# A change to a kernel

A Trainium2 kernel in raw Bass. Each change is traced through the code before it is run; then its result is given, and at the end why.

## The inputs

From the reference program:

~~~python
D_MODEL = 1024
BATCH = 1
SEQ = 512
DEPTH = 1
DEC_BATCH = 8
DEC_SEQ = 1
PAST_LEN = 2048
PAGE_SIZE = 128
MIX_WIDTH = D_MODEL
HEAD_DIM = 64
ATTN_WIDTH = MIX_WIDTH // 2
N_Q_HEADS = ATTN_WIDTH // HEAD_DIM
N_KV_HEADS = 2
GQA_GROUP = N_Q_HEADS // N_KV_HEADS
KV_WIDTH = N_KV_HEADS * HEAD_DIM
WINDOW = 128
GM_WIDTH = MIX_WIDTH - ATTN_WIDTH
GM_GROUPS = 4
GM_DIM = GM_WIDTH // GM_GROUPS
CHUNK = 128
D_FF = 2816
PLE_DIM = 256
IN_COLS = ATTN_WIDTH + 2 * KV_WIDTH + 2 * GM_WIDTH
SPLITS = (ATTN_WIDTH, ATTN_WIDTH + KV_WIDTH, ATTN_WIDTH + 2 * KV_WIDTH,
          ATTN_WIDTH + 2 * KV_WIDTH + GM_WIDTH)
RMS_EPS = 1e-6
LN_EPS = 1e-5
ATTN_SCALE = HEAD_DIM ** -0.5
kernel_name = "hymba_swa_sink_gmlp_macaron_step"
_drawn_inputs = setup_inputs
def setup_inputs(seed: int = 0) -> dict:
    key = jax.random.key(seed)
    ks = iter(jax.random.split(key, 40))
    f32 = jnp.float32
    L, D, F = DEPTH, D_MODEL, D_FF
    def nrm(shape, scale):
        return jax.random.normal(next(ks), shape, f32) * scale
    def gain(shape):
        return 1.0 + nrm(shape, 0.05)
    return {
        "x_prompt": nrm((BATCH, SEQ, D), 1.0),
        "x_sample": nrm((DEC_BATCH, DEC_SEQ, D), 1.0),
        "cache_k_win": nrm((L, DEC_BATCH, WINDOW, N_KV_HEADS, HEAD_DIM), 1.0),
        "cache_v_win": nrm((L, DEC_BATCH, WINDOW, N_KV_HEADS, HEAD_DIM), 1.0),
        "p_prompt": nrm((L, BATCH, SEQ, PLE_DIM), 1.0),
        "p_sample": nrm((L, DEC_BATCH, DEC_SEQ, PLE_DIM), 1.0),
        "g_ffn1": gain((L, D)),
        "w1_ffn1": nrm((L, D, F), D ** -0.5),
        "w3_ffn1": nrm((L, D, F), D ** -0.5),
        "w2_ffn1": nrm((L, F, D), F ** -0.5),
        "g_mix": gain((L, D)),
        "w_in": nrm((L, D, IN_COLS), D ** -0.5),
        "b_in": nrm((L, IN_COLS), 0.02),
        "attn_sinks": nrm((L, N_Q_HEADS), 0.5),
        "gm_ln_g": gain((L, GM_WIDTH)),
        "gm_ln_b": nrm((L, GM_WIDTH), 0.02),
        "gm_w_s": nrm((L, GM_GROUPS, CHUNK, CHUNK), CHUNK ** -0.5),
        "gm_b_s": 1.0 + nrm((L, GM_GROUPS, CHUNK), 0.1),
        "w_out": nrm((L, MIX_WIDTH, D), MIX_WIDTH ** -0.5),
        "b_out": nrm((L, D), 0.02),
        "g_ffn2": gain((L, D)),
        "w1_ffn2": nrm((L, D, F), D ** -0.5),
        "w3_ffn2": nrm((L, D, F), D ** -0.5),
        "w2_ffn2": nrm((L, F, D), F ** -0.5),
        "g_ple": gain((L, D)),
        "w_ple_gate": nrm((L, D, D), D ** -0.5),
        "w_ple_proj": nrm((L, PLE_DIM, D), PLE_DIM ** -0.5),
        "g_final": gain((D,)),
    }
def setup_inputs(seed=0):
    import zlib
    import numpy as np
    out = dict(_drawn_inputs(seed))
    spreads = {}
    factors = {'attn_sinks': 8.0, 'gm_ln_b': 2.855, 'b_out': 3.337, 'g_ffn2': 3.458, 'g_ple': 169.957}
    for name, (base, spread) in spreads.items():
        noise = np.random.default_rng([zlib.crc32(name.encode()), seed]).standard_normal(out[name].shape)
        drawn = base * np.exp(spread * noise) if base else spread * noise
        out[name] = __import__('jax').numpy.asarray(drawn.astype(out[name].dtype))
    for name, factor in factors.items():
        out[name] = (out[name] * factor).astype(out[name].dtype)
    return out
~~~

## The kernel

This version passes the check below. Parts that the changes do not touch are left out, as marked.

~~~python
import collections
from contextlib import ExitStack
import concourse.bass as bass
from concourse import mybir
F32 = mybir.dt.float32
F32R = mybir.dt.float32r
I32 = mybir.dt.int32
ALU = mybir.AluOpType
ACT = mybir.ActivationFunctionType
AX_X = mybir.AxisListType.X
P = 128
D, FF, PLE = 1024, 2816, 256
TP, TS = 512, 8
T = TP + TS
HALF = T // 2
NB = TP // P
KD, KF, KP = D // P, FF // P, PLE // P
HD, NQ, NKV, GQ = 64, 8, 2, 4
GM, GG = 512, 4
W = 128
RMS_EPS, LN_EPS = 1e-6, 1e-5
SCALE = HD ** -0.5
NEG = -1.0e30
GELU_C = 0.7978845608028654
GELU_K = 0.044715 ** 0.5
RSQRT_SEED = 1597463007.0
IN_ORDER = ("k", "v", "g0", "q0", "g1", "q1", "g2", "q2", "g3", "q3", "u0", "u1", "u2", "u3")
IN_PAIR = (0, 1, 2, 0, 1, 0, 1, 0, 1, 0, 1, 0, 1, 0)
STAT_BANK = (None, 7, 7, 7, 0)
Y_PAIR = (3, 2, 0, 1, 1)
ITEM_UNIT = (4, 5, 6, 7, 8, 9, 10, 11)
C_BOUT, C_Q, C_K, C_V, C_U, C_G, C_FIN, C_LNG, C_LNB, N_COLS = 32, 40, 44, 45, 46, 50, 54, 62, 66, 70
Q = HALF
N_IN = 14
SLOT_CELL = (1, 3, 5, 8, 10, 12)
MIX_SLOTS = (3, 2, 0, 1)
LAST_SLOTS = (5, 0, 1, 2, 3, 4)
CELL = {"a22": 0, "a11": 1, "a12": 2, "s1": 3, "s3": 4, "s2": 5, "s4": 6}
B11, B21, B22, U1, T3, U2, T4 = range(7)
XO_ORDER = (B11, U1, U2, B21, B22, T3, T4)
PRODUCT = {1: ("a11", B11, 0, True), 5: ("s1", U1, 2, True), 4: ("a22", T4, 0, False), 6: ("s2", U2, 0, False),
           2: ("a12", B21, 1, True), 3: ("s4", B22, 2, False), 7: ("s3", T3, 0, False)}
UNIT_SIDE = (1, 0, 1, 0, 0, 1, 0, 1, 0, 1, 1, 0, 1, 0, 0, 1, 0, 1)
STD_PAIR = (0, 1, 2, 0, 1, 2, 0, 3)
LAST_DOWN_BANKS = ((6, 1), (0, 1), (2, 2), (6, 1), (0, 1), (2, 1), (0, 1), (2, 1))
CHUNKS = ((0, 1, 2), (3, 4, 5), (6, 7), (8, 9, 10))
GROUPS = ((0, 1), (2, 3, 4), (5, 6, 7))
LAST_GROUPS = ((0, 1, 2), (3, 4, 5), (6, 7))
N_STD = 8
N_UNIT = 18
UNIT_STEPS = ("w_sum13", "w_hi_a", "w_sum24", "w_hi_13", "w_lo_a", "w_hi_24", "w_lo_13", "w_hi_22", "w_lo_24",
              "w_lo_22")
def ffn_loads():
    loads = [("up", (0, 1, 2)), ("up", (3, 4, 5)), ("up", (6, 7))]
    chunk = 0
    for p in range(2, KF // 2):
        loads += [("unit", 2 * p - 4), ("unit", 2 * p - 3)]
        if p in (3, 6, 8, 10):
            loads += [("down", chunk, ms) for ms in (LAST_GROUPS if chunk == 3 else GROUPS)]
            chunk += 1
    return loads
# ... lines 62 to 64 left out
    def prep(i):
        if i >= len(loads):
            return [("w", "next", r) for r in range(3)]
        kind, *arg = loads[i]
        if kind == "unit":
            return [(name, arg[0]) for name in UNIT_STEPS]
        if kind == "up":
            return [("w", "up", n) for n in arg[0]]
        return [("w", "down", arg[0], m) for m in arg[1]]
# ... lines 74 to 156 left out
def last_keys(s):
    if s == 0:
        return [("in", u) for u in range(N_IN)]
    return [("gate", 0), ("proj", 0), ("proj", 1)] + [("gate", m) for m in range(1, KD)]
# ... lines 161 to 176 left out
        for key in (last_keys(0) + [("out", m) for m in range(KD)] if s == 0 else last_keys(1)):
# ... lines 178 to 180 left out
    cell, slot, free, raw, index = {}, {}, {}, {}, {}
    def tile(key, s_, parts=1):
        c = SLOT_CELL[s_]
        slot[key], cell[key] = s_, c
        free[key] = max(used[c], used[c + 1])
        used[c] = used[c + 1] = done[key]
        arrived[s_] += 16 * parts
        raw[key] = arrived[s_]
        index[key] = len(index)
# ... lines 190 to 245 left out
    def put(u, k, *stages):
        extra[(u, k)] = list(stages) + extra.get((u, k), [])
# ... lines 248 to 271 left out
def hybrid_decoder_layer(nc, a, o):
    steps = mixer_steps()
    ffn = ffn_steps()
    done, cell, slot, free, raw, index = weight_plan(ffn)
    with ExitStack() as ctx:
        def sb(name, shape, dt=F32, scope=ctx):
            return scope.enter_context(nc.sbuf_tensor(name, shape, dt))
        def skip(scope, nbytes, name):
            sb(name, [P, nbytes // 4], scope=scope)
        def sem(name):
            return ctx.enter_context(nc.semaphore(name))
# ... lines 283 to 294 left out
        rs = sb("rs", [P, 8])
        rs_i = sb("rs_i", [P, 8], I32)
        rs_t = sb("rs_t", [P, 8])
        W_CELL, XO = 512 * 4, 7 * 4 * Q * 4
# ... lines 299 to 301 left out
                w_raw = sb("w_raw", [P, 14, 512], scope=under)
# ... lines 303 to 313 left out
        W_END = 28 * W_CELL + 2 * 4096
# ... lines 315 to 329 left out
            gv_rows = sb("gv_rows", [P, 2, GM], scope=s)
# ... lines 331 to 334 left out
            g_rows = sb("g_rows", [P, NB + 1, GM], scope=s)
            k_t = sb("k_t", [P, T], scope=s)
            v_t = sb("v_t", [P, T], scope=s)
            ws_t = sb("ws_t", [P, GG, P], scope=s)
            bs_all = sb("bs_all", [P, GG, P], scope=s)
            lng = sb("lng", [P, GM], scope=s)
            lnb = sb("lnb", [P, GM], scope=s)
# ... lines 342 to 348 left out
            sp = sb("sp", [P, T], scope=s)
# ... lines 350 to 358 left out
            mv = sb("mv", [P, NB + 1, 2], scope=s)
            w00 = sb("w00", [TS, GG], scope=s)
            w00_diag = sb("w00_diag", [TS, GG, TS], scope=s)
            s_sink = sb("s_sink", [64, 1], scope=s)
            s_st = sb("s_st", [64, 8], scope=s)
            q_diag = sb("q_diag", [P, TS, NQ], scope=s)
            qk_new = sb("qk_new", [P, TS, NQ], scope=s)
            s_keys = sb("s_keys", [P, 64], scope=s)
            s_pv = sb("s_pv", [P, TS, NQ], scope=s)
            s_o = sb("s_o", [P, TS, NQ], scope=s)
        with ExitStack() as s:
            skip(s, W_END + 2 * KD * T * 4, "skip_last")
            p_rows = sb("p_rows", [P, NB, PLE], scope=s)
            ps_rows = sb("ps_rows", [P, PLE], scope=s)
            p_t = sb("p_t", [P, KP, T], scope=s)
            p_hi = sb("p_hi", [P, KP, T], F32R, s)
            p_lo = sb("p_lo", [P, KP, T], F32R, s)
# ... lines 376 to 381 left out
        ps = ctx.enter_context(nc.psum_tensor("ps", [P, 8, 512], F32))
        raw_in = [sem(f"raw_in{i}") for i in range(10)]
        w_hi_ready, w_lo_ready = sem("w_hi_ready"), sem("w_lo_ready")
# ... lines 385 to 399 left out
        a_ready, tanh_ready = sem("a_ready"), sem("tanh_ready")
        ab_ready, ab_scaled = sem("ab_ready"), sem("ab_scaled")
        h_ready, h_hi_ready, h_lo_ready = sem("h_ready"), sem("h_hi_ready"), sem("h_lo_ready")
        w_summed, unit_hi, unit_lo, unit_lo22 = sem("w_summed"), sem("unit_hi"), sem("unit_lo"), sem("unit_lo22")
        snapped, combined, c21_done = sem("snapped"), sem("combined"), sem("c21_done")
        gate_made, x_added = sem("gate_made"), sem("x_added")
        w_negated, down_lo = sem("w_negated"), sem("down_lo")
        lo_in = [sem(f"lo_in{i}") for i in range(2)]
        xn_made, xo_summed = sem("xn_made"), sem("xo_summed")
        xo_hi_ready, xo_lo_ready = sem("xo_hi_ready"), sem("xo_lo_ready")
        mix_in = sem("mix_in")
        cache_in, ws_in = sem("cache_in"), sem("ws_in")
        mask_ready = sem("mask_ready")
        z_scaled, z_done = sem("z_scaled"), sem("z_done")
        gelu_sq, gelu_arg, gelu_tanh = sem("gelu_sq"), sem("gelu_arg"), sem("gelu_tanh")
        gelu_done = sem("gelu_done")
        cache_turned, cache_taken = sem("cache_turned"), sem("cache_taken")
        ws_turned, ws_taken, ws_ready = sem("ws_turned"), sem("ws_taken"), sem("ws_ready")
        g_turned, g_taken = sem("g_turned"), sem("g_taken")
        kv_turned, kv_taken = sem("kv_turned"), sem("kv_taken")
        ws_summed, bs_ready = sem("ws_summed"), sem("bs_ready")
        g_centred, g_gained, g_normed = sem("g_centred"), sem("g_gained"), sem("g_normed")
        scored, masked, max_ready = sem("scored"), sem("masked"), sem("max_ready")
        exp_done, sum_ready = sem("exp_done"), sem("sum_ready")
        probs_turned = sem("probs_turned")
        probs_taken = sem("probs_taken")
        o_made, o_taken = sem("o_made"), sem("o_taken")
        o_turned, o_hi, o_lo = sem("o_turned"), sem("o_hi"), sem("o_lo")
        spatial_made, spatial_taken = sem("spatial_made"), sem("spatial_taken")
        gm_ready, gm_hi, gm_lo = sem("gm_ready"), sem("gm_hi"), sem("gm_lo")
# ... lines 430 to 443 left out
        out_done = sem("out_done")
        def pair(i, width=HALF):
            return ps[:, 2 * i:2 * i + 2, 0:width]
        def keys(bp, r):
            return 2 * W if bp or r else W
        def halves(ap):
            return ap.rearrange("p (h t) -> p h t", h=2)
        def col(c):
            return cols[:, c:c + 1]
        def w_at(t, key):
            c = cell[key]
            width = 2 * len(CHUNKS[key[2]]) * P if key[0] == "down" else KD * P
            return t[:, c:c + 2, :].rearrange("p a c -> p (a c)")[:, 0:width]
        def w_cells(t, s, j, name, n=1):
            c = cell[("unit", s, j)] + CELL[name]
            return t[:, c:c + n, :].rearrange("p a c -> p (a c)")
        def xo_at(t, op):
            return t[:, op, :, :].rearrange("p k t -> p (k t)")
        def flat(ap):
            return ap.rearrange("p a t -> p (a t)")
        def banks(first, step):
            return ps[:, first:first + step + 1:step, 0:HALF]
        def down_banks(c, m):
            if c == 3:
                return LAST_DOWN_BANKS[m]
            return ((6, 1), (3 - 3 * UNIT_SIDE[(3, 9, 13)[c]], 1))[m % 2]
        down_index = {key: i for i, key in enumerate(key for key in index if key[0] == "down")}
        summed = [("up", 0, n) for n in range(2, N_STD)] + [("up", 1, n) for n in range(3, N_STD)]
        by_pool = {key: i for i, key in enumerate(key for key in index if key[0] != "down" and key not in summed)}
        def lo_wait(eng, key):
            if key in by_pool:
                eng.wait_ge(w_lo_ready, by_pool[key] + 1)
            elif key in down_index:
                eng.wait_ge(down_lo, down_index[key] + 1)
            else:
                i = summed.index(key)
                eng.wait_ge(lo_in[i % 2], 16 * (i // 2 + 1))
        def std_key(s, arg):
            kind, *rest = arg
            if kind == "next":
                return last_keys(s)[rest[0]]
            return (kind, s, *rest)
# ... lines 486 to 495 left out
            def slot_free(key):
                if free[key]:
                    sp_.wait_ge(unit_done, free[key])
            def load(key, src):
                slot_free(key)
                kn = src.shape[1]
                dst = w_at(w_raw, key).rearrange("p (k c) -> p k c", k=kn)
                sp_.dma_start(dst, src).then_inc(raw_in[slot[key]], 16)
# ... lines 504 to 579 left out
        def _(act):
            def split_hi(key):
                act.wait_ge(raw_in[slot[key]], raw[key])
                nc.scalar.activation(w_at(wh, key), w_at(w_raw, key), ACT.Copy).then_inc(w_hi_ready, 1)
                if key in summed:
                    act.wait_ge(w_hi_ready, index[key] + 1)
                    nc.scalar.activation(w_at(wl, key), w_at(wh, key).bitcast(F32), ACT.Copy,
                                         scale=-1.0).then_inc(w_negated, 1)
            def x_hi(stat, m):
                act.wait_ge(sq_added, 9 * stat + m - 8)
                act.wait_ge(x_ready, 8 * stat + m - 7)
                nc.scalar.activation(xg[stat][0][:, m, :], x[:, m, :], ACT.Copy,
                                     scale=col(8 * stat + m)).then_inc(xg_hi_ready, 1)
                nc.scalar.activation(sq[:], x[:, m, :], ACT.Square).then_inc(sq_made, 1)
            def spread(stat):
                act.wait_ge(stat_spread, stat + 1)
                nc.scalar.activation(rstd[:, 0:TP], ps[:, 6, :], ACT.Copy).then_inc(rstd_ready, 1)
                nc.scalar.activation(rstd[:, TP:T], ps[:, 7, 8:8 + TS], ACT.Copy).then_inc(rstd_ready, 1)
# ... lines 598 to 743 left out
            for kind, *arg in steps:
# ... lines 745 to 773 left out
                elif kind == "gelu_mid":
                    act.wait_ge(gelu_arg, n_gelu)
                    nc.scalar.activation(tb, tb, ACT.Tanh, scale=GELU_C).then_inc(gelu_tanh, 1)
                elif kind == "g_turn":
                    g, bank = arg[0], 4
# ... lines 779 to 783 left out
                elif kind == "kv_turn":
# ... lines 785 to 791 left out
                    act.dma_start(o["v_win_prompt"][0, 0].rearrange("w h d -> w (h d)"), v_rows[:, NB - 1, :]
                                  ).then_inc(out_done, 16)
                    act.dma_start(o["k_win_prompt"][0, 0].rearrange("w h d -> w (h d)"), k_rows[:, 0, :]
                                  ).then_inc(out_done, 16)
                    act.dma_start(o["v_win_sample"][0, :, W - 1].rearrange("b h d -> b (h d)"), v_rows[0:TS, NB, :]
                                  ).then_inc(out_done, 16)
                    act.dma_start(o["k_win_sample"][0, :, W - 1].rearrange("b h d -> b (h d)"), k_rows[0:TS, 1, :]
                                  ).then_inc(out_done, 16)
                elif kind == "soft":
                    i = arg[0]
# ... lines 802 to 808 left out
                elif kind == "p_turn":
# ... lines 810 to 812 left out
                    nc.scalar.activation(probs_t[:, b, :, 0:kn, :],
                                         ps[:, 6, :].rearrange("p (c k q) -> p c k q", c=NKV, k=2)[:, :, 0:kn, :],
                                         ACT.Copy).then_inc(probs_taken, 1)
                elif kind == "o_turn":
                    i = arg[0]
                    act.wait_ge(o_turned, i + 1)
                    nc.scalar.activation(mix_hi[:, i // 2, 256 * (i % 2):256 * (i % 2) + 256], ps[:, 7, 256:512],
                                         ACT.Copy).then_inc(o_hi, 1)
                elif kind == "spatial" and arg[0] >= 2:
                    b = arg[0] - 2
                    act.wait_ge(g_normed, b + 1)
                    if b == 0:
                        act.dma_start(o["gm_v_prompt"][0, 0], gv_rows[:, b, :]).then_inc(out_done, 16)
                    else:
                        act.dma_start(o["gm_v_sample"][0].rearrange("b t c -> (b t) c"), gv_rows[0:TS, b, :]
                                      ).then_inc(out_done, 16)
                elif kind == "gm":
                    g = arg[0]
                    act.wait_ge(gm_ready, g + 1)
                    nc.scalar.activation(mix_hi[:, 4 + g, :], sp[:], ACT.Copy, scale=0.5).then_inc(gm_hi, 1)
                elif kind == "s_softmax":
                    act.wait_ge(s_max, 1)
# ... lines 835 to 841 left out
                        nc.scalar.activation(mix_hi[part, 0:4, TP:T],
                                             s_o[part, :, c * GQ:(c + 1) * GQ].rearrange("p s j -> p j s"),
                                             ACT.Copy).then_inc(s_hi, 1)
            for m in range(KD):
                split_hi(mix_keys[N_IN + m + 3])
                x_hi(2, m)
            act.wait_ge(out_done, 16 * 8)
            ffn_stage(1)
            act.wait_ge(p_ready, KP)
            nc.scalar.activation(p_hi[:], p_t[:], ACT.Copy).then_inc(pple_hi, 1)
            for key in last_keys(1)[3:6]:
                split_hi(key)
            spread(3)
            for m in range(KD):
# ... lines 856 to 859 left out
                act.wait_ge(z_ready, m + 1)
                nc.scalar.activation(tb, ta, ACT.Tanh, scale=0.5).then_inc(gate_ready, 1)
                act.wait_ge(sq_added, 28 + m)
                act.wait_ge(x_ready, 24 + m + 1)
# ... lines 864 to 868 left out
            for b in (1, 3):
                act.wait_ge(y_turned, b + 2)
                for h in range(2):
                    nc.scalar.activation(y[:, b, h * 512:(h + 1) * 512], ps[:, 2 * Y_PAIR[b] + h, :],
                                         ACT.Copy, scale=rs[:, b:b + 1]).then_inc(y_ready[b], 1)
        @block.gpsimd
        def _(pool):
            def split_lo(key):
                if key[0] == "down":
                    return
                if key in summed:
                    _, s, n = key
                    i = summed.index(key)
                    pool.wait_ge(w_negated, i + 1)
                    if i > 1:
                        pool.wait_ge(lo_in[i % 2], 16 * (i // 2))
                    pool.dma_start(w_at(wl, key).rearrange("p (k c) -> p k c", k=KD),
                                   w_dram[up_names[s][n % 2]][:, :, n // 2 * P:n // 2 * P + P],
                                   accum_op=ALU.add).then_inc(lo_in[i % 2], 16)
                    return
                pool.wait_ge(w_hi_ready, index[key] + 1)
                nc.gpsimd.tensor_tensor(w_at(wl, key), w_at(w_raw, key), w_at(wh, key).bitcast(F32),
                                        ALU.subtract).then_inc(w_lo_ready, 1)
            def clear_ssq(stat):
                if stat > 1:
                    pool.wait_ge(stat_summed, stat - 1)
                nc.gpsimd.memset(ssq[:], 0.0).then_inc(sq_added, 1)
            def add_square(stat, m):
                pool.wait_ge(sq_added, 9 * stat - 8)
                pool.wait_ge(sq_made, 8 * stat + m - 7)
                nc.gpsimd.tensor_tensor(ssq[:], ssq[:], sq[:], ALU.add).then_inc(sq_added, 1)
            def ffn_stage(s):
                for kind, *arg in ffn:
                    if kind == "w":
                        split_lo(std_key(s, arg))
                    elif kind == "w_lo_22":
                        j, = arg
                        g = N_UNIT * s + j
                        pool.wait_ge(unit_hi, 4 * g + 4)
                        nc.gpsimd.tensor_tensor(w_cells(wl, s, j, "a22"), w_a2[:, g % 2, 512:1024],
                                                w_cells(wh, s, j, "a22").bitcast(F32),
                                                ALU.subtract).then_inc(unit_lo22, 1)
                    elif kind == "h_lo" and 0 < arg[0] < 10:
                        p, = arg
                        k = 2 * p % KD
                        pool.wait_ge(h_hi_ready, 11 * s + p + 1)
                        nc.gpsimd.tensor_tensor(flat(h_lo[:, k:k + 2, :]), flat(abuf[:, p % 2, :, :]),
                                                flat(h_hi[:, k:k + 2, :]).bitcast(F32),
                                                ALU.subtract).then_inc(h_lo_ready, 1)
                    elif kind == "x_add" and arg[0] == 3:
                        if arg[1] == 0:
                            clear_ssq(2 * s + 1)
                        add_square(2 * s + 1, arg[1])
            nc.gpsimd.memset(ident[:], 0.0).then_inc(consts_ready, 1)
            nc.gpsimd.memset(ones[:], 1.0).then_inc(consts_ready, 1)
            nc.gpsimd.memset(var[:], 1.0).then_inc(consts_ready, 1)
            pool.wait_ge(consts_ready, 3)
            nc.gpsimd.affine_select(out=ident[:], in_=ident[:], compare_op=ALU.not_equal, fill=1.0, base=0,
                                    pattern=[[-1, P]], channel_multiplier=1).then_inc(consts_ready, 1)
# ... lines 928 to 930 left out
            clear_ssq(2)
            pool.wait_ge(unit_done, done[("down", 0, 3, KD - 1)])
            nc.gpsimd.memset(mask[:], 0.0).then_inc(mask_ready, 1)
            nc.gpsimd.memset(q_diag[:], 0.0).then_inc(s_diag_clear, 1)
            pool.wait_ge(mask_ready, 1)
            nc.gpsimd.affine_select(out=mask[:, 0, :], in_=mask[:, 0, :], compare_op=ALU.is_ge, fill=NEG, base=0,
                                    pattern=[[-1, 2 * W]], channel_multiplier=1).then_inc(mask_ready, 1)
            nc.gpsimd.affine_select(out=mask[:, 1, :], in_=mask[:, 1, :], compare_op=ALU.is_ge, fill=NEG, base=W,
                                    pattern=[[-1, 2 * W]], channel_multiplier=1).then_inc(mask_ready, 1)
            pool.wait_ge(mask_ready, 3)
            nc.gpsimd.affine_select(out=mask[:, 1, :], in_=mask[:, 1, :], compare_op=ALU.is_ge, fill=NEG, base=0,
                                    pattern=[[1, 2 * W]], channel_multiplier=-1).then_inc(mask_ready, 1)
            for kind, *arg in steps:
                if kind == "gemm" and arg[1] == 4 and arg[0] > 0:
                    split_lo(mix_keys[arg[0] + 2])
                elif kind == "out" and arg == [0, 4]:
                    split_lo(("out", 2))
                elif kind == "norm" and arg[0] >= NB - 1:
                    b = arg[0]
                    i, n = b - NB + 1, P if b < NB else TS
                    v = gv_rows[0:n, i, :]
                    pool.wait_ge(g_centred, i + 1)
                    nc.gpsimd.tensor_tensor(v, g_rows[0:n, b, :], lng[0:n, :], ALU.mult).then_inc(g_gained, 1)
                    pool.wait_ge(g_gained, i + 1)
                    nc.gpsimd.tensor_tensor(v, v, lnb[0:n, :], ALU.add).then_inc(g_normed, 1)
                elif kind == "ws_turn":
                    pool.wait_ge(ws_taken, 1)
                    nc.gpsimd.affine_select(out=ws_t[:], in_=ws_t[:], compare_op=ALU.is_ge, fill=0.0, base=0,
                                            pattern=[[0, GG], [1, P]], channel_multiplier=-1).then_inc(ws_ready, 1)
            for m in range(KD):
                split_lo(mix_keys[N_IN + m + 3])
                add_square(2, m)
            ffn_stage(1)
            for key in last_keys(1)[3:6]:
                split_lo(key)
            clear_ssq(4)
# ... lines 967 to 973 left out
        def _(dve):
            chain = [0]
            def link(ins):
                chain[0] += 1
                ins.then_inc(dve_step, 1)
                dve.wait_ge(dve_step, chain[0])
            def rsqrt():
                link(nc.vector.tensor_scalar(rs_i[:], var[:].bitcast(I32), 1, None, ALU.logical_shift_right))
                link(nc.vector.tensor_scalar(rs[:].bitcast(I32), rs_i[:], -1.0, RSQRT_SEED, ALU.mult, ALU.add))
                for _ in range(3):
                    link(nc.vector.scalar_tensor_tensor(out=rs_t[:], in0=rs[:], scalar=-0.5, in1=rs[:], op0=ALU.mult,
                                                        op1=ALU.mult))
                    link(nc.vector.tensor_tensor(rs_t[:], rs_t[:], var[:], ALU.mult))
                    link(nc.vector.scalar_tensor_tensor(out=rs[:], in0=rs_t[:], scalar=1.5, in1=rs[:], op0=ALU.add,
                                                        op1=ALU.mult))
# ... lines 989 to 1001 left out
            def stat_diag(stat):
                stat_rsqrt(stat)
                nc.vector.tensor_tensor(diag[:, 0:TP].rearrange("p (b t) -> p b t", t=P),
                                        ident[:].unsqueeze(1).broadcast_to([P, NB, P]),
                                        rs[:, 0:NB].unsqueeze(2).broadcast_to([P, NB, P]),
                                        ALU.mult).then_inc(diag_ready, 1)
                nc.vector.tensor_scalar(diag[0:TS, TP:T], ident[0:TS, 0:TS], rs[0:TS, NB:NB + 1], None,
                                        ALU.mult).then_inc(diag_ready, 1)
            def x_lo(stat, m):
                dve.wait_ge(xg_hi_ready, 8 * stat + m + 1)
                nc.vector.scalar_tensor_tensor(out=xg[stat][1][:, m, :], in0=x[:, m, :], scalar=col(8 * stat + m),
                                               in1=xg[stat][0][:, m, :].bitcast(F32),
                                               op0=ALU.mult, op1=ALU.subtract).then_inc(xg_lo_ready, 1)
            def take_turned(dst, p):
                nc.vector.tensor_copy(dst[:, 0:TP], ps[:, 2 * p, :])
                return nc.vector.tensor_copy(dst[:, TP:T], ps[:, 2 * p + 1, 0:TS])
            def ffn_stage(s):
                if s:
                    dve.wait_ge(out_done, 16 * 8)
                for kind, *arg in ffn:
# ... lines 1022 to 1155 left out
                    elif kind == "h_lo" and arg[0] in (0, 10):
# ... lines 1157 to 1161 left out
                        nc.vector.tensor_tensor(flat(h_lo[:, k:k + 2, :]), flat(abuf[:, p % 2, :, :]),
                                                flat(h_hi[:, k:k + 2, :]).bitcast(F32),
                                                ALU.subtract).then_inc(h_lo_ready, 1)
                    elif kind == "x_add":
                        c, m = arg
                        dve.wait_ge(unit_done, done[("down", s, c, m)])
                        if c:
                            dve.wait_ge(x_added, 24 * s + 8 * c)
# ... lines 1170 to 1195 left out
            nc.vector.tensor_copy(cols[:, KD:N_COLS], ps[:, 7, KD:N_COLS]).then_inc(cols_ready, 1)
            dve.wait_ge(cols_ready, 2)
            link(nc.vector.tensor_scalar(cols_g[:, KD:N_COLS], cols[:, KD:N_COLS], GELU_K, None, ALU.mult))
            ffn_stage(0)
            n_gelu = 0
            for kind, *arg in steps:
                if kind == "stat_sum":
                    stat_diag(1)
                elif kind == "evac":
                    u, name = arg[0], IN_ORDER[arg[0]]
                    if u == 0:
                        dve.wait_ge(rstd_ready, 4)
                    else:
# ... lines 1209 to 1269 left out
                elif kind == "o_turn":
# ... lines 1271 to 1273 left out
                    nc.vector.tensor_tensor(mix_lo[:, i // 2, part], ps[:, 7, 256:512],
                                            mix_hi[:, i // 2, part].bitcast(F32), ALU.subtract).then_inc(o_lo, 1)
                elif kind == "norm_stats":
                    b = arg[0]
                    n = P if b < NB else TS
                    dve.wait_ge(g_taken, GG)
                    link(nc.vector.bn_stats(bn[0:n, b, :], g_rows[0:n, b, :]))
                    link(nc.vector.bn_aggr(mv[0:n, b, :], bn[0:n, b, :]))
                    link(nc.vector.tensor_scalar(var[0:n, b:b + 1], mv[0:n, b, 1:2], 4 * LN_EPS, None, ALU.add))
                elif kind == "norm_rsqrt":
                    rsqrt()
                elif kind == "norm":
                    b = arg[0]
                    n = P if b < NB else TS
                    v = g_rows[0:n, b, :]
                    nc.vector.tensor_scalar(v, v, mv[0:n, b, 0:1], rs[0:n, b:b + 1], ALU.subtract,
                                            ALU.mult).then_inc(g_centred, 1)
                elif kind == "ws_sum":
                    dve.wait_ge(ws_summed, 1)
                    for g in range(GG):
                        nc.vector.scalar_tensor_tensor(out=bs_all[:, g, :], in0=ps[:, 4, g * P:(g + 1) * P],
                                                       scalar=col(C_LNB + g), in1=bs_all[:, g, :], op0=ALU.mult,
                                                       op1=ALU.add).then_inc(bs_ready, 1)
                elif kind == "spatial":
                    g = arg[0]
                    dve.wait_ge(spatial_made, g + 1)
                    if g:
                        dve.wait_ge(gm_lo, g)
                    dve.wait_ge(bs_ready, GG)
                    nc.vector.scalar_tensor_tensor(out=sp[:, 0:TP].rearrange("p (b t) -> p b t", t=P),
                                                   in0=ps[:, 4, :].rearrange("p (b t) -> p b t", t=P),
                                                   scalar=col(C_LNG + g),
                                                   in1=bs_all[:, g:g + 1, :].broadcast_to([P, NB, P]),
                                                   op0=ALU.mult, op1=ALU.add)
                    nc.vector.tensor_scalar(sp[:, TP:T], ps[:, 5, 384:384 + TS], col(C_LNG + g), bs_all[:, g, 0:1],
                                            ALU.mult, ALU.add).then_inc(spatial_taken, 1)
                elif kind == "gm":
                    g = arg[0]
                    dve.wait_ge(spatial_taken, g + 1)
                    dve.wait_ge(gelu_done, GG + g + 1)
                    nc.vector.tensor_tensor(sp[:], sp[:], gu[:, g % 2, :], ALU.mult).then_inc(gm_ready, 1)
                elif kind == "gm_lo":
                    g = arg[0]
                    dve.wait_ge(gm_hi, g + 1)
                    nc.vector.scalar_tensor_tensor(out=mix_lo[:, 4 + g, :], in0=sp[:], scalar=0.5,
                                                   in1=mix_hi[:, 4 + g, :].bitcast(F32), op0=ALU.mult,
                                                   op1=ALU.subtract).then_inc(gm_lo, 1)
                elif kind == "s_build":
                    nc.vector.tensor_tensor(w00_diag[:], ident[0:TS, 0:TS].unsqueeze(1).broadcast_to([TS, GG, TS]),
                                            w00[:].unsqueeze(2).broadcast_to([TS, GG, TS]),
                                            ALU.mult).then_inc(w00_ready, 1)
                    dve.wait_ge(s_diag_clear, 1)
                    dve.wait_ge(z_done, IN_ORDER.index("q3") + 1)
                    for c in range(NKV):
                        part = slice(c * HD, (c + 1) * HD)
# ... lines 1329 to 1410 left out
        def _(pe):
            def k_step(key, i, src, sk, bank, step, first, last):
                c = cell[key] + i // 4
                w0 = i % 4 * P
                for n, (w, m_) in enumerate(((wh, src[0]), (wh, src[1]), (wl, src[0]))):
                    for h in range(2):
                        ins = pe.matmul(ps[:, bank + step * h, 0:HALF], w[:, c, w0:w0 + P],
                                        m_[:, sk, h * HALF:(h + 1) * HALF],
                                        start=(first and n == 0), stop=(last and n == 2))
                return ins
            def unit(key, src, p, ready=None, between=()):
                lo_wait(pe, key)
                for k in range(KD):
                    if ready:
                        pe.wait_ge(ready[0], ready[1] + k + 1)
                    for k_, stage in between:
                        if k_ == k:
                            stage()
                    ins = k_step(key, k, src, k, 2 * p, 1, k == 0, k == KD - 1)
                ins.then_inc(unit_done, 1)
            def stat_sum(stat):
                pe.wait_ge(sq_added, 9 * stat)
                bank = STAT_BANK[stat]
                for b in range(NB + 1):
                    n = P if b < NB else TS
                    ins = pe.matmul(ps[0:n, bank, b:b + 1], ssq[:, b * P:b * P + n], ones[:, 0:1], start=True, stop=True)
                ins.then_inc(stat_summed, 1)
            def stat_out(stat):
                pe.wait_ge(diag_ready, 2 * (stat + 1))
                pe.matmul(ps[:, 6, :], ones[:], diag[:, 0:TP], start=True, stop=True)
                pe.matmul(ps[:, 7, 8:8 + TS], ones[0:TS, :], diag[0:TS, TP:T], start=True,
                          stop=True).then_inc(stat_spread, 1)
            def turn(dst, src, n=P):
                return pe.transpose(dst, src, ident[0:n, 0:n])
            def turn_tile(rows_, s_rows, c, p):
                for b in range(NB):
                    turn(ps[:, 2 * p, b * P:(b + 1) * P], rows_[:, b, c * P:(c + 1) * P])
                return turn(ps[:, 2 * p + 1, 0:TS], s_rows[0:TS, c * P:(c + 1) * P], TS)
# ... lines 1449 to 1524 left out
            def first_stat_out():
                pe.wait_ge(cols_ready, 2)
                stat_out(0)
            def ffn_stage(s, vectors=None):
                src = xg[2 * s]
                for kind, *arg in ffn:
                    if kind == "up":
                        n, = arg
                        ready, between = None, []
                        if n < 3:
                            if s:
                                pe.wait_ge(x_ready, 8 + 6 + n)
                            if n == 0:
                                ready = (xg_lo_ready, 16 * s)
                                if s:
                                    between = [(6, lambda: stat_sum(2))]
                            elif n == 1:
                                between = [(6, lambda: stat_out(2))] if s else [(1, vectors), (5, first_stat_out)]
                        elif n == 3:
                            pe.wait_ge(a_ready, 4 * s + 1)
                        elif n == 4:
                            pe.wait_ge(ab_ready, 4 * s + 1)
                        elif n == 5:
                            pe.wait_ge(a_ready, 4 * s + 2)
                        elif n == 6:
                            pe.wait_ge(ab_ready, 4 * s + 2)
                        else:
                            pe.wait_ge(rstd_ready, 2 * (2 * s + 1))
                        unit(("up", s, n), src, STD_PAIR[n], ready, between)
                    elif kind == "prod":
                        product(s, *arg)
                    elif kind == "down":
                        down(s, *arg)
                    elif kind == "down_a":
                        down(s, 3, arg[0], 0)
                    elif kind == "down_b":
                        down(s, 3, arg[0], 1)
                    elif kind == "p_turn" and s:
                        k, = arg
                        if k == 0:
                            pe.wait_ge(p_in, 16)
                            pe.wait_ge(ps_in, 16)
                            pe.wait_ge(x_ready, 16 + 4)
                        turn_tile(p_rows, ps_rows, k, 3 - k).then_inc(p_turned, 1)
# ... lines 1569 to 1579 left out
            def turn_vectors():
                pe.wait_ge(rows_in, 16 * 10)
                pe.wait_ge(x_odd, 3)
                pe.transpose(ps[:, 7, 0:N_COLS], rows[0:N_COLS, :], ident[0:N_COLS, 0:N_COLS]).then_inc(cols_turned, 1)
            ffn_stage(0, turn_vectors)
            for kind, *arg in steps:
# ... lines 1586 to 1678 left out
                elif kind == "p_turn":
# ... lines 1680 to 1683 left out
                    else:
                        pe.wait_ge(probs_taken, 2 * i + r)
                    for c in range(NKV):
                        for k in range(keys(i % 2, r) // W):
# ... lines 1688 to 1690 left out
                elif kind == "values":
                    i = arg[0]
                    bp = i % 2
                    pe.wait_ge(probs_taken, 2 * i + 2)
                    if i:
                        pe.wait_ge(o_lo, i)
# ... lines 1697 to 1710 left out
                    ins.then_inc(o_turned, 1)
                elif kind == "spatial":
                    g = arg[0]
                    pe.wait_ge(g_centred, NB + 1)
                    pe.wait_ge(ws_ready, 1)
                    pe.wait_ge(w00_ready, 1)
                    if g:
                        pe.wait_ge(spatial_taken, g)
                    else:
                        pe.wait_ge(s_out, 1)
                    for b in range(NB):
                        pe.matmul(ps[:, 4, b * P:(b + 1) * P], g_rows[:, b, g * P:(g + 1) * P], ws_t[:, g, :],
                                  start=True, stop=True)
                    pe.matmul(ps[:, 5, 384:384 + TS], g_rows[0:TS, NB, g * P:(g + 1) * P], w00_diag[:, g, :],
                              start=True, stop=True).then_inc(spatial_made, 1)
                elif kind == "s_scores":
                    pe.wait_ge(s_built, 1)
                    pe.wait_ge(masked, 7)
                    for b in range(TS):
                        pe.matmul(ps[:, 5, b * NQ:(b + 1) * NQ], cache_k_t[:, b, :], q_diag[:, b, :],
                                  start=True, stop=True)
                    pe.matmul(ps[0:64, 5, 64:65], qk_new[:].rearrange("p s h -> p (s h)"), ones[:, 0:1],
                              start=True, stop=True).then_inc(s_scored, 1)
                elif kind == "s_softmax":
                    pe.wait_ge(s_taken, 1)
                    pe.transpose(ps[0:64, 5, 128:256], s_keys[:], ident[:]).then_inc(s_turned, 1)
                elif kind == "s_probs":
                    pe.wait_ge(s_normed, 1)
                    pe.wait_ge(masked, 8)
                    pe.transpose(ps[:, 5, 0:64], s_p[:, 0:W], ident[0:64, 0:64])
                    pe.matmul(ps[:, 5, 64:128], ones[0:64, :], s_new[:], start=True, stop=True).then_inc(s_p_turned, 1)
                elif kind == "s_values":
                    pe.wait_ge(s_p_taken, 2)
# ... lines 1744 to 1780 left out
            def turn_back(b, ks):
                n = P if b < NB else TS
                for k in ks:
                    ins = pe.transpose(ps[0:n, 2 * Y_PAIR[b] + k // 4, (k % 4) * P:(k % 4 + 1) * P],
                                       xf[:, k, b * P:b * P + n], ident[:])
                return ins
# ... lines 1787 to 1808 left out
_INS = ["x_prompt", "x_sample", "cache_k_win", "cache_v_win", "p_prompt", "p_sample", "g_ffn1", "w1_ffn1", "w3_ffn1",
        "w2_ffn1", "g_mix", "w_in", "b_in", "attn_sinks", "gm_ln_g", "gm_ln_b", "gm_w_s", "gm_b_s", "w_out", "b_out",
        "g_ffn2", "w1_ffn2", "w3_ffn2", "w2_ffn2", "g_ple", "w_ple_gate", "w_ple_proj", "g_final"]
_OUTS = [("y_prompt", (1, TP, D)), ("y_sample", (TS, 1, D)), ("k_win_prompt", (1, 1, W, NKV, HD)),
         ("v_win_prompt", (1, 1, W, NKV, HD)), ("k_win_sample", (1, TS, W, NKV, HD)),
         ("v_win_sample", (1, TS, W, NKV, HD)), ("gm_v_prompt", (1, 1, W, GM)), ("gm_v_sample", (1, TS, 1, GM))]
def kernel(**inputs):
# ... lines 1816 to 1820 left out
    arrays, ins, outs = {}, {}, {}
    for name in _INS:
        arr = _np.ascontiguousarray(inputs[name])
        arrays[f"in_{name}_dram"] = arr
        ins[name] = nc.dram_tensor(f"in_{name}_dram", arr.shape, _mybir.dt.from_np(arr.dtype),
                                   kind="ExternalInput").ap()
    for name, shape in _OUTS:
        outs[name] = nc.dram_tensor(f"out_{name}_dram", shape, _mybir.dt.float32, kind="ExternalOutput").ap()
# ... lines 1829 to 1832 left out
~~~

## The check

Each version is built for the chip and then run in the instruction-level simulator with its race detector on. The run must end, and the outputs must be finite and agree with the reference within bounds. A version can fail by a data race, a semaphore race, a deadlock, NaN or inf, wrong values, a read of memory that it has not written, or a refusal by the build. The simulator fills memory that was never written with NaN and refuses most reads of bytes that still belong to an earlier tile. The race detector takes semaphore waits and drains, with what follows from them, as order. Queue order serves between TensorE's matmuls and transposes, except in the row-tile case below; on another engine it does not order a compute instruction's write after an earlier compute instruction's read, whatever the distance. It also counts as data races, when nothing orders them, two engines on one PSUM bank and 32-partition quadrant, reads included; two matmuls from different row tiles of one tiling mode into one bank and quadrant; and two Pool instructions in which different Q7 cores both read or both write the same 16 partitions, the cores being counted from each operand's start partition. A wait on an engine's compute instruction covers its earlier compute instructions. Most reads of SBUF or PSUM bytes last written under another tensor's name are refused, padding included.

## Change 1, to the kernel above

~~~diff
--- before.py
+++ after.py
@@ -366,6 +366,7 @@
             s_keys = sb("s_keys", [P, 64], scope=s)
             s_pv = sb("s_pv", [P, TS, NQ], scope=s)
             s_o = sb("s_o", [P, TS, NQ], scope=s)
+            s_sp = sb("s_sp", [P, GG, TS], scope=s)
         with ExitStack() as s:
             skip(s, W_END + 2 * KD * T * 4, "skip_last")
             p_rows = sb("p_rows", [P, NB, PLE], scope=s)
@@ -403,7 +404,7 @@
         w_summed, unit_hi, unit_lo, unit_lo22 = sem("w_summed"), sem("unit_hi"), sem("unit_lo"), sem("unit_lo22")
         snapped, combined, c21_done = sem("snapped"), sem("combined"), sem("c21_done")
         gate_made, x_added = sem("gate_made"), sem("x_added")
-        w_negated, down_lo = sem("w_negated"), sem("down_lo")
+        w_negated, down_lo, out_lo = sem("w_negated"), sem("down_lo"), sem("out_lo")
         lo_in = [sem(f"lo_in{i}") for i in range(2)]
         xn_made, xo_summed = sem("xn_made"), sem("xo_summed")
         xo_hi_ready, xo_lo_ready = sem("xo_hi_ready"), sem("xo_lo_ready")
@@ -418,6 +419,7 @@
         g_turned, g_taken = sem("g_turned"), sem("g_taken")
         kv_turned, kv_taken = sem("kv_turned"), sem("kv_taken")
         ws_summed, bs_ready = sem("ws_summed"), sem("bs_ready")
+        norm_ready = sem("norm_ready")
         g_centred, g_gained, g_normed = sem("g_centred"), sem("g_gained"), sem("g_normed")
         scored, masked, max_ready = sem("scored"), sem("masked"), sem("max_ready")
         exp_done, sum_ready = sem("exp_done"), sem("sum_ready")
@@ -469,12 +471,16 @@
             return ((6, 1), (3 - 3 * UNIT_SIDE[(3, 9, 13)[c]], 1))[m % 2]
         down_index = {key: i for i, key in enumerate(key for key in index if key[0] == "down")}
         summed = [("up", 0, n) for n in range(2, N_STD)] + [("up", 1, n) for n in range(3, N_STD)]
-        by_pool = {key: i for i, key in enumerate(key for key in index if key[0] != "down" and key not in summed)}
+        first_out = [("out", m) for m in range(3)]
+        by_pool = {key: i for i, key in enumerate(key for key in index if key[0] != "down" and key not in summed
+                                                  and key not in first_out)}
         def lo_wait(eng, key):
             if key in by_pool:
                 eng.wait_ge(w_lo_ready, by_pool[key] + 1)
             elif key in down_index:
                 eng.wait_ge(down_lo, down_index[key] + 1)
+            elif key in first_out:
+                eng.wait_ge(out_lo, first_out.index(key) + 1)
             else:
                 i = summed.index(key)
                 eng.wait_ge(lo_in[i % 2], 16 * (i // 2 + 1))
@@ -818,6 +824,13 @@
                     act.wait_ge(o_turned, i + 1)
                     nc.scalar.activation(mix_hi[:, i // 2, 256 * (i % 2):256 * (i % 2) + 256], ps[:, 7, 256:512],
                                          ACT.Copy).then_inc(o_hi, 1)
+                elif kind == "norm":
+                    b = arg[0]
+                    n = P if b < NB else TS
+                    v = g_rows[0:n, b, :]
+                    act.wait_ge(norm_ready, 2)
+                    nc.scalar.activation(v, v, ACT.Identity, bias=mv[0:n, b, 0:1],
+                                         scale=rs[0:n, b:b + 1]).then_inc(g_centred, 1)
                 elif kind == "spatial" and arg[0] >= 2:
                     b = arg[0] - 2
                     act.wait_ge(g_normed, b + 1)
@@ -874,7 +887,7 @@
         @block.gpsimd
         def _(pool):
             def split_lo(key):
-                if key[0] == "down":
+                if key[0] == "down" or key in first_out:
                     return
                 if key in summed:
                     _, s, n = key
@@ -1199,7 +1212,12 @@
             ffn_stage(0)
             n_gelu = 0
             for kind, *arg in steps:
-                if kind == "stat_sum":
+                if [kind, *arg] in (["gemm", 13, 2], ["gemm", 13, 6], ["out", 0, 6]):
+                    key = first_out[{2: 0, 6: 1}[arg[1]] if kind == "gemm" else 2]
+                    dve.wait_ge(w_hi_ready, index[key] + 1)
+                    nc.vector.tensor_tensor(w_at(wl, key), w_at(w_raw, key), w_at(wh, key).bitcast(F32),
+                                            ALU.subtract).then_inc(out_lo, 1)
+                elif kind == "stat_sum":
                     stat_diag(1)
                 elif kind == "evac":
                     u, name = arg[0], IN_ORDER[arg[0]]
@@ -1282,12 +1300,12 @@
                     link(nc.vector.tensor_scalar(var[0:n, b:b + 1], mv[0:n, b, 1:2], 4 * LN_EPS, None, ALU.add))
                 elif kind == "norm_rsqrt":
                     rsqrt()
-                elif kind == "norm":
-                    b = arg[0]
-                    n = P if b < NB else TS
-                    v = g_rows[0:n, b, :]
-                    nc.vector.tensor_scalar(v, v, mv[0:n, b, 0:1], rs[0:n, b:b + 1], ALU.subtract,
-                                            ALU.mult).then_inc(g_centred, 1)
+                    nc.vector.scalar_tensor_tensor(out=mv[:, 0:NB, 0:1], in0=mv[:, 0:NB, 0:1], scalar=-1.0,
+                                                   in1=rs[:, 0:NB].unsqueeze(2), op0=ALU.mult,
+                                                   op1=ALU.mult).then_inc(norm_ready, 1)
+                    nc.vector.scalar_tensor_tensor(out=mv[0:TS, NB, 0:1], in0=mv[0:TS, NB, 0:1], scalar=-1.0,
+                                                   in1=rs[0:TS, NB:NB + 1], op0=ALU.mult,
+                                                   op1=ALU.mult).then_inc(norm_ready, 1)
                 elif kind == "ws_sum":
                     dve.wait_ge(ws_summed, 1)
                     for g in range(GG):
@@ -1300,12 +1318,14 @@
                     if g:
                         dve.wait_ge(gm_lo, g)
                     dve.wait_ge(bs_ready, GG)
+                    if g == 0:
+                        link(nc.vector.tensor_copy(s_sp[:].rearrange("p g s -> p (g s)"), ps[:, 5, 384:384 + GG * TS]))
                     nc.vector.scalar_tensor_tensor(out=sp[:, 0:TP].rearrange("p (b t) -> p b t", t=P),
-                                                   in0=ps[:, 4, :].rearrange("p (b t) -> p b t", t=P),
+                                                   in0=ps[:, 4 + 2 * (g % 2), :].rearrange("p (b t) -> p b t", t=P),
                                                    scalar=col(C_LNG + g),
                                                    in1=bs_all[:, g:g + 1, :].broadcast_to([P, NB, P]),
                                                    op0=ALU.mult, op1=ALU.add)
-                    nc.vector.tensor_scalar(sp[:, TP:T], ps[:, 5, 384:384 + TS], col(C_LNG + g), bs_all[:, g, 0:1],
+                    nc.vector.tensor_scalar(sp[:, TP:T], s_sp[:, g, :], col(C_LNG + g), bs_all[:, g, 0:1],
                                             ALU.mult, ALU.add).then_inc(spatial_taken, 1)
                 elif kind == "gm":
                     g = arg[0]
@@ -1714,15 +1734,20 @@
                     pe.wait_ge(g_centred, NB + 1)
                     pe.wait_ge(ws_ready, 1)
                     pe.wait_ge(w00_ready, 1)
-                    if g:
-                        pe.wait_ge(spatial_taken, g)
+                    if g > 1:
+                        pe.wait_ge(spatial_taken, g - 1)
+                    elif g:
+                        pe.wait_ge(probs_taken, 16)
                     else:
                         pe.wait_ge(s_out, 1)
+                    if g == 0:
+                        for g_ in range(GG):
+                            pe.matmul(ps[:, 5, 384 + g_ * TS:384 + (g_ + 1) * TS], g_rows[0:TS, NB, g_ * P:(g_ + 1) * P],
+                                      w00_diag[:, g_, :], start=True, stop=True)
                     for b in range(NB):
-                        pe.matmul(ps[:, 4, b * P:(b + 1) * P], g_rows[:, b, g * P:(g + 1) * P], ws_t[:, g, :],
+                        ins = pe.matmul(ps[:, 4 + 2 * (g % 2), b * P:(b + 1) * P], g_rows[:, b, g * P:(g + 1) * P], ws_t[:, g, :],
                                   start=True, stop=True)
-                    pe.matmul(ps[:, 5, 384:384 + TS], g_rows[0:TS, NB, g * P:(g + 1) * P], w00_diag[:, g, :],
-                              start=True, stop=True).then_inc(spatial_made, 1)
+                    ins.then_inc(spatial_made, 1)
                 elif kind == "s_scores":
                     pe.wait_ge(s_built, 1)
                     pe.wait_ge(masked, 7)
~~~

### Trace

1. The hunks, in order:
   - `s_sp` [P, 4, 8], 128 bytes per partition, is added at the end of the mixer scope.
   - Semaphores `out_lo` and `norm_ready` are added.
   - `first_out` = ("out", 0..2) leaves `by_pool`, and `lo_wait` gains an `out_lo` branch.
   - ACT gains a "norm" branch on `g_rows`, `mv` and `rs`, incrementing `g_centred`.
   - Pool's `split_lo` skips `first_out`.
   - DVE does those three splits at gemm 13/2, gemm 13/6 and out 0/6.
   - DVE's "norm" is removed. `norm_rsqrt` now rewrites the mean in `mv` and increments `norm_ready` twice.
   - DVE "spatial" copies bank 5 columns 384:416 to `s_sp` at g=0, reads bank 4 or 6, and takes the sample part from `s_sp`.
   - PE "spatial" has new waits, four sample matmuls at g=0, and alternating banks 4 and 6.

2. Do the low-part counts still match? `mix_keys[arg[0] + 2]` gives mix_keys[14] = out 0 at gemm 12, mix_keys[15] = out 1 at gemm 13, and out 2 at `arg == [0, 4]`. Pool returns for exactly these three and resumes with mix_keys[17] = out 3 in the later loop. `by_pool` omits the same three keys, so out 3 takes the number that out 0 used to have, and Pool's increment for it has that number. `out_lo` reaches 1, 2, 3 in key order from one engine. The counts agree.

3. Are the DVE splits ordered against the buffers? DVE waits `w_hi_ready >= index[key] + 1`. ACT incremented that after `raw_in`, and the load had waited `unit_done >= free[key]`, so earlier PE reads of the `wl` cells are behind it. The earlier writers of those cells are behind PE's own low-part waits. The following load into the slot waits for the unit that consumed `out_lo`. Writes of `wl` by DVE therefore have both sides ordered. Both inputs are SBUF tensors starting at partition 0, which the Trainium skill's Vector engine page allows without a quadrant hazard.

4. Can these splits deadlock or be skipped? gemm 13/2 handles out 0, whose Pool place was gemm 12/4. gemm 13/6 handles out 1, formerly 13/4. out 0/6 handles out 2, formerly 0/4. Each DVE place is two or more sub-steps after the old Pool place, so the high part has been requested by then. PE starts out 1 and out 2 later if units are sequential. `mixer_steps` is partly left out, so the existence of sub-steps 2 and 6, and any DVE branch they shadow, cannot be settled; printed code shows only sub-step 4.

5. Does the new mean arithmetic equal the old? Before: (v - mean) * rs. Now mv = (mean * -1.0) * rs, and ACT forms v * rs + mv, the same value. Shapes: `mv[:, 0:NB, 0:1]` is [128, 4, 1] and `rs[:, 0:NB].unsqueeze(2)` is [128, 4, 1]. The sample row is [8, 1] on both. Every mean was written by a linked `bn_aggr` before `norm_rsqrt`. `rsqrt()` ends in a link, so `rs` is complete. The two instructions write disjoint columns, and `norm_ready` ends at 2, which ACT awaits. ACT takes per-partition scale and bias pointers, and identity is a cheap function present in every table set.

6. Does ACT's in-place write of `g_rows` race? DVE waited `g_taken >= GG`, and its `bn_stats` reads are linked before `norm_ready`. That closes both the read-after-write and the write-after-read. Pool awaits `g_centred >= 1` for b=3 and 2 for b=4. This needs blocks 3 and 4 first in the step order, which the diff keeps, since ACT walks the same `steps`. PE waits 5 = NB + 1.

7. Is `rs` later overwritten under ACT? The next `rsqrt` comes with stat 2. DVE first waits `spatial_made`, which follows PE's wait for `g_centred >= 5`, which follows every ACT read. The same chain covers DVE's own reads through `norm_ready`. The reuse is ordered.

8. Sample matmuls, by hand. g_ = 0 writes 384:392, 1 writes 392:400, 3 writes 408:416, all inside the 512-column bank 5. `start=True` clears bits and not data, so the earlier slices survive. Each slice is a single matmul with nothing to accumulate. `g_rows[0:8, 4]` is ready by `g_centred`, `w00_diag` by `w00_ready`. The gate `s_out >= 1` that guarded the old 384:392 write still stands at g=0, though which columns the sample values occupy is left out.

9. Who writes `s_sp` first? At g=0, after `spatial_made >= 1`, DVE copies [128, 32] and links, so the wait makes it visible before `tensor_scalar`. At g=1, 2, 3 it reads slices 8:16, 16:24, 24:32 of the same tensor. The final `ins.then_inc` is on the fourth prompt matmul, and TensorE matmuls complete in program order, so the sample ones are covered. PE no longer writes bank 5 for g >= 1, so the copy meets no concurrent write from spatial.

10. Bank rotation. g=0 uses bank 4. g=1 uses bank 6 after `probs_taken >= 16`. g=2 uses bank 4 after `spatial_taken >= 1`. g=3 uses bank 6 after `spatial_taken >= 2`. `spatial_taken` sits on DVE's second instruction, after the bank read, and covers it. During PE's g=1, DVE reads banks 4 and 5, never 6. Formerly `spatial_taken, g` also bounded PE; nothing in `g_rows` or `ws_t` is rewritten there.

11. Is 16 reachable and sufficient? "values" waits `2 * i + 2`, and `mix_hi[:, i // 2]` with two halves gives i = 0..7, so the last count is 16. It is incremented by ACT's copy out of bank 6, the last softmax reader. A deadlock would need p_turn 7 after spatial 1 on PE; `s_probs`, which precedes `s_out`, already awaits `masked >= 8`, so the eighth scores are behind it. The exact p_turn place is left out.

12. Is bank 6 used by something else then? `stat_out(2)` comes in the next stage, after the out units consume all gated parts. The banks of the out units are not printed. If an out unit held pair 3 while spatial 1 or 3 ran, it would clash. Nothing printed shows that.

13. Space: 128 bytes. The total cannot be formed, and the growth is small. Later tensors over those bytes write before reading, and the last `s_sp` read precedes `spatial_taken` 4 and hence the last gated part.

14. Weighing: no printed line yields a fault. The riskiest new access is spatial 1 writing bank 6, closed against the probabilities by `pe.wait_ge(probs_taken, 16)`. What remains is in unprinted step order and out-unit banks: a race on bank 6 or a hang on `out_lo`. The forecast is a pass.

Verdict before the run: it passes the check (chance of passing: 75 in 100).

### Result

The version passed the check. It also gave the right result on a Trainium2 chip.

## Why change 1 passed

A near version failed with a data race:

~~~text
PsumBankConflict: PSUM bank conflict (core 0): PE WRITE(ps) and the earlier DVE READ(ps) both use PSUM bank 5, partitions 0-31, and nothing orders them: the earlier instruction is DVE instruction #556 and engine PE is only synchronized with DVE instructions through #553.
[cut]
~~~

From that version to this one (the hunks that bear on the fault; 5 others are left out):

~~~diff
--- before.py
+++ after.py
@@ -367,4 +367,5 @@
             s_pv = sb("s_pv", [P, TS, NQ], scope=s)
             s_o = sb("s_o", [P, TS, NQ], scope=s)
+            s_sp = sb("s_sp", [P, GG, TS], scope=s)
         with ExitStack() as s:
             skip(s, W_END + 2 * KD * T * 4, "skip_last")
@@ -1308,4 +1319,6 @@
                         dve.wait_ge(gm_lo, g)
                     dve.wait_ge(bs_ready, GG)
+                    if g == 0:
+                        link(nc.vector.tensor_copy(s_sp[:].rearrange("p g s -> p (g s)"), ps[:, 5, 384:384 + GG * TS]))
                     nc.vector.scalar_tensor_tensor(out=sp[:, 0:TP].rearrange("p (b t) -> p b t", t=P),
                                                    in0=ps[:, 4 + 2 * (g % 2), :].rearrange("p (b t) -> p b t", t=P),
@@ -1313,6 +1326,5 @@
                                                    in1=bs_all[:, g:g + 1, :].broadcast_to([P, NB, P]),
                                                    op0=ALU.mult, op1=ALU.add)
-                    s0 = 384 + TS * (g % 2)
-                    nc.vector.tensor_scalar(sp[:, TP:T], ps[:, 5, s0:s0 + TS], col(C_LNG + g), bs_all[:, g, 0:1],
+                    nc.vector.tensor_scalar(sp[:, TP:T], s_sp[:, g, :], col(C_LNG + g), bs_all[:, g, 0:1],
                                             ALU.mult, ALU.add).then_inc(spatial_taken, 1)
                 elif kind == "gm":
@@ -1729,10 +1741,12 @@
                     else:
                         pe.wait_ge(s_out, 1)
-                    s0 = 384 + TS * (g % 2)
+                    if g == 0:
+                        for g_ in range(GG):
+                            pe.matmul(ps[:, 5, 384 + g_ * TS:384 + (g_ + 1) * TS], g_rows[0:TS, NB, g_ * P:(g_ + 1) * P],
+                                      w00_diag[:, g_, :], start=True, stop=True)
                     for b in range(NB):
-                        pe.matmul(ps[:, 4 + 2 * (g % 2), b * P:(b + 1) * P], g_rows[:, b, g * P:(g + 1) * P], ws_t[:, g, :],
+                        ins = pe.matmul(ps[:, 4 + 2 * (g % 2), b * P:(b + 1) * P], g_rows[:, b, g * P:(g + 1) * P], ws_t[:, g, :],
                                   start=True, stop=True)
-                    pe.matmul(ps[:, 5, s0:s0 + TS], g_rows[0:TS, NB, g * P:(g + 1) * P], w00_diag[:, g, :],
-                              start=True, stop=True).then_inc(spatial_made, 1)
+                    ins.then_inc(spatial_made, 1)
                 elif kind == "s_scores":
                     pe.wait_ge(s_built, 1)
~~~

The weak place is PSUM bank 5 once PE may run one spatial step ahead of DVE. Beside the waits made at every g, PE waits at g=1 only `pe.wait_ge(probs_taken, 16)`, and from g=2 only `pe.wait_ge(spatial_taken, g - 1)`. Neither covers DVE's read for the preceding g. Alternating `ps[:, 4 + 2 * (g % 2), ...]` separates the prompt parts into banks 4 and 6.

The near version kept the sample part in bank 5 for every g, moving only columns with `s0 = 384 + TS * (g % 2)`. Different columns do not help: the check, and the Trainium skill's PSUM page, count by bank and quadrant. Its message names a PE write and DVE read #556 on bank 5, partitions 0-31, with PE synchronized only through #553. The pair is likely the g=1 sample matmul against the g=0 `tensor_scalar`.

Here all four sample matmuls run under `if g == 0:` behind `s_out`. DVE waits for `spatial_made` and copies columns 384:416 once into `s_sp`. Every `tensor_scalar` then reads SBUF, so spatial steps 1 to 3 touch bank 5 on neither engine. `link` makes the copy visible before its first reader. PE's in-order matmuls let the increment on the last prompt matmul cover the sample ones.

The trace in hindsight. The forecast was right. Step 9 decided it: "PE no longer writes bank 5 for g >= 1", with the copy behind `spatial_made`; step 10 added the alternation of banks 4 and 6. Step 14 ranked the bank 6 write as riskiest, whereas the near run shows bank 5 was where it broke. Steps 4, 6, 11 and 12 rested partly on left-out step order or on unprinted banks of the out units. The pass settles these for the simulator: no hang on `out_lo` or `probs_taken`, and no clash on bank 6.

To carry over. When a wait is loosened so that PE runs one step ahead and its output alternates between banks, check every other output of that step: one left in a single PSUM bank and quadrant still conflicts with the other engine's read, whatever its columns.
